# A change to a kernel

A Trainium2 kernel in raw Bass. Each change is traced through the code before it is run; then its result is given, and at the end why.

## The inputs

From the reference program:

~~~python
D_MODEL = 1024
BATCH = 1
SEQ = 512
DEPTH = 1
CHUNK = 64
MIX_WIDTH = D_MODEL
LRU_WIDTH = MIX_WIDTH // 2
ATT_WIDTH = MIX_WIDTH - LRU_WIDTH
LRU_BLOCKS = 8
LRU_BLOCK_W = LRU_WIDTH // LRU_BLOCKS
CONV_W = 4
LRU_C = 8.0
ATT_HEADS = 8
ATT_HEAD_DIM = ATT_WIDTH // ATT_HEADS
Q_BLOCK = 128
D_FF = -(-8 * D_MODEL // (3 * 256)) * 256
IN_COLS = 2 * LRU_WIDTH + 3 * ATT_WIDTH
EPS = 1e-6
GRID_W = 64
HEAD_DIM = 64
NA_HEADS = 8
NA_KH_MAX = 8
NA_KW = 16
NA_QBLK = 16
NA_BAND = 2 * NA_KW
NA_W = NA_HEADS * HEAD_DIM
GQA_HEADS = 8
GQA_KV_HEADS = 2
GQA_QBLK = 128
ROPE_THETA = 10000.0
GQA_Q_W = GQA_HEADS * HEAD_DIM
GQA_KV_W = GQA_KV_HEADS * HEAD_DIM
MEM_TOKENS = 256
MEM_HEADS = 4
MEM_HEAD_DIM = 128
MEM_W = MEM_HEADS * MEM_HEAD_DIM
N_BRANCH = 3
BRANCH_WIDTH = 512
GATE_W = N_BRANCH * D_MODEL
IN_W = 3 * NA_W + GQA_Q_W + 2 * GQA_KV_W + MEM_W + GATE_W
N_EXPERTS = 16
EC_CAPACITY_FACTOR = 2
D_FF_EXPERT = 1024
LN_EPS = 1e-5
RMS_EPS = 1e-6
NEG_INF = -1e30
def setup_inputs(seed=0):
    out = dict(first_inputs(seed))
    for name, value in second_inputs(seed + 1).items():
        if name != "x":
            out[name + "_2"] = value
    return out
def setup_inputs(seed=0):
    import zlib
    import numpy as np
    out = dict(_drawn_inputs(seed))
    spreads = {}
    factors = {'b_rg': 8.0,
     'b_ig': 8.0,
     'b_gate_2': 8.0,
     'na_rpb_2': 28.167,
     'gqa_q_gain_2': 8.0,
     'gqa_k_gain_2': 8.0,
     'ln2_b_2': 2.751}
    for name, (base, spread) in spreads.items():
        noise = np.random.default_rng([zlib.crc32(name.encode()), seed]).standard_normal(out[name].shape)
        drawn = base * np.exp(spread * noise) if base else spread * noise
        out[name] = __import__('jax').numpy.asarray(drawn.astype(out[name].dtype))
    for name, factor in factors.items():
        out[name] = (out[name] * factor).astype(out[name].dtype)
    return out
~~~

## The kernel

This version passes the check below. Parts that the changes do not touch are left out, as marked.

~~~python
from contextlib import ExitStack
import numpy as np
import concourse.bass as bass
from concourse import mybir
P = 128
S = 512
D = 1024
KT = D // P
TT = S // P
UC = 256
DFF = 2816
E = 16
# ... lines 13 to 21 left out
ALPHA = 2.0 ** 0.25
# ... lines 23 to 28 left out
AX = mybir.AxisListType.X
C_ID, C_LT, C_NEG, C_NAM, C_ONE, C_TC = 0, 128, 256, 384, 480, 608
# ... lines 31 to 33 left out
V_GMIX, V_GFFN, V_CW, V_CB, V_BRG, V_BIG, V_LAM, V_GLRU, V_GATT, V_BG, V_GQ = 0, 8, 16, 32, 36, 40, 44, 48, 52, 56, 80
V_N = 80 + 128
V_GFIN = V_N
class Step:
    def __init__(self, kind, counts, after=None, kw=None, dst=None, src=None,
# ... lines 39 to 41 left out
                 att=None, h=0, half=0, n=0, hs=(), qt=(), nkt=(), a=None):
        self.kind, self.counts, self.after, self.kw, self.dst, self.src = kind, counts, after, kw, dst, src
        self.u, self.w, self.c0, self.K, self.mode, self.evac = u, w, c0, K, mode, evac
        self.nt, self.row0, self.who, self.r0 = nt, row0, who, r0
        self.dh, self.dl, self.nf, self.T, self.scale = dh, dl, nf, T, scale
        self.perm, self.f32, self.const, self.n0 = perm, f32, const, n0
        self.d, self.grow, self.rows = d, grow, rows
        self.k0, self.cols = k0, cols
        self.att, self.h, self.half, self.n, self.qt, self.nkt, self.a = att, h, half, n, qt, nkt, a
# ... lines 51 to 53 left out
    at = {}
    for st in plan:
        st.at = dict(at)
        for s, n in st.counts.items():
            at[s] = at.get(s, 0) + n
        st.end = dict(at)
    return at
def build(nc, x, w_in, w_out, w_ffn_in, w_ffn_out, mem, w_in2, w_memkv, w_branch, w_out2, w_router,
# ... lines 62 to 64 left out
    def at(name, kb, shape, dt=F32):
        return nc.alloc_sbuf_tensor_at(name, shape, dt, offset=base + int(kb * 1024), align_bytes=32)
# ... lines 67 to 82 left out
    LC = at("LC", 80.5, [P, 4, S])
    LI = at("LI", 88.5, [P, 4, S])
    YL_ = at("YL_", 80.5, [P, 4, S])
    SE = at("SE", 64, [P, 2, 2, S])
# ... lines 87 to 93 stand in the diff
    TMP = at("TMP", 189.5, [P, 4, S])
    VN = at("VN", 72, [P, TT, 512])
    GQT = at("GQT", 88, [P, TT, 512])
    R0 = 96.5
# ... lines 98 to 119 left out
    LNC = at("LNC", 180.9375, [P, 2, KT])
    GT = [at(f"GT{i}", kb, [P, 2, 2, S]) for i, kb in enumerate((72, 88, R0 + 40))]
    MG = at("MG", R0 + 48, [P, KT, S])
    X = at("X", 160.5, [P, TT, D])
    ONCE.update({n: [X[:, 2 * i + h, :] for h in range(2)] for i, n in enumerate(IN_X)})
    B48 = at("B48", 160.5, [P, 8, 8, 48])
    CST = at("CST", 176.5, [P, C_N1])
    VEC = at("VEC", 180, [P, V_N + KT])
    ST = at("ST", 181, [P, 128])
# ... lines 129 to 168 left out
    ps = [ctx.enter_context(nc.psum_tensor(f"bank{i}", [P, 512], F32)) for i in range(8)]
    LIN, SB, TR, PV = ps[0:3], ps[3:5], ps[5:7], ps[7]
# ... lines 171 to 174 left out
    TX8 = [TR[0], TR[1], SB[0], SB[1], LIN[1], LIN[2], LIN[0], TR[0]]
    ones = CST[:, C_ONE:C_ONE + P]
    def vec(c, n=1):
        return VEC[:, c:c + n]
# ... lines 179 to 185 stand in the diff
    consts_in, vec_in, mem_in, rows_in, b48_in, xre_in, out_in, bd_in, bd0, moe_in = (
        sem(n) for n in "consts_in vec_in mem_in rows_in b48_in xre_in out_in bd_in bd0 moe_in".split())
    xd = nc.dram_tensor("x_saved", (S, D), F32, kind="Internal").ap().rearrange("(t p) d -> p t d", p=P)
    win_rpb = nc.dram_tensor("win_rpb", (16, 120, 48), F32, kind="Internal").ap()
# ... lines 190 to 195 left out
    def wait(e, name, values, less=0):
        v = values.get(name, 0) - less
        if v > 0:
            e.wait_ge(s[name], v)
# ... lines 200 to 203 left out
    def add(kind, counts, **kw):
        st = Step(kind, counts, **kw)
        plan.append(st)
        return st
    def unit(w, c0, K, mode, evac, dst=None, src="x", nt=S, row0=0, k0=0, split=0, **kw):
# ... lines 209 to 222 left out
        if split:
            counts.update(res=split, evA=sh[:split].count("act"), evD=sh[:split].count("dve"))
        st = add("unit", counts, u=len(units), w=w, c0=c0, K=K, mode=mode, evac=evac, dst=dst, src=src,
                 nt=nt, row0=row0, who=sh, r0=len(results), k0=k0, cols=512 if mode == "wide" else UC, kw=kw)
        units.append(st)
        take_banks(st)
        st.now = range(split or nres)
        return st
    def rest(st, now=None):
# ... lines 232 to 239 left out
    def in_parts(*args, parts, **kw):
        made = []
        def part(i):
            return lambda: rest(made[0], range(i, i + 1)) if i else made.append(unit(*args, split=1, **kw))
        return [part(i) for i in range(parts)]
# ... lines 245 to 250 left out
    def tx(src, dh, dl, nf, T, scale=None, perm=False, f32=False, const=1.0, **kw):
        st = add("tx", dict(tx_ps=nf, tx_hi=nf, tx_lo=0 if f32 else nf), src=src, dh=dh, dl=dl, nf=nf,
                 T=T, scale=scale, perm=perm, f32=f32, const=const, n0=len(txs), kw=kw)
        txs.extend([st] * nf)
        return st
    def rms(src, dst, d, grow=None, **kw):
        return add("rms", dict(sd=TT, rc=TT, nrm=TT), src=src, dst=dst, d=d, grow=grow, kw=kw)
    atts = []
    def attention(kind, heads, halves, fill, after):
        n = heads * halves
        mine = []
        narrow.append(True)
        def s_step(i):
            h, half = divmod(i, halves)
            if kind == "stick":
                half = halves - 1 - half
            a = add("S", dict(qk=2), att=kind, h=h, half=half, n=len(atts), after=after(i), r0=len(results))
            a.counts.update(dict(e_ab=2) if kind == "stick" else dict(mx=2))
            if kind != "mem":
                a.hs, a.qt = [2 * h, 2 * h + 1], [half, half]
            else:
                a.hs, a.qt = [h, h], [2 * half, 2 * half + 1]
            a.nkt = [half + 1] * 2 if kind == "stick" else [4, 4] if kind == "gqa" else [2, 2]
            a.keyed = keyed[i // 8] if kind == "stick" else nak0 if kind == "na" and i < 8 else a.after
            mine.append(a)
            atts.append(a)
        def w_step(i):
            add("W", dict(p=2), a=mine[i])
        def x_step(i):
            add("X", dict(p=2), a=mine[i])
        def n_step(i):
            mine[i].norm = add("N", dict(rcp=1, pn=1), a=mine[i])
        def fill_step(i):
            for f in fill.get(i, ()):
                f()
        def t_step(i):
            add("T", dict(tr=1), a=mine[i])
# ... lines 288 to 294 stand in the diff
            for f, lag in turn:
                if f is fill_step or 0 <= i - lag < n:
                    f(i - lag)
        narrow.clear()
        return mine[-1].o
# ... lines 300 to 306 left out
    tx(XN, XH, XL, KT, TT, scale=V_GMIX, feeds="x", by_token=True)
    for j in range(2):
        unit(win, UC * j, KT, "F", "copy", dst=lambda r, j=j: LX[:, 2 * j + r, 3:])
        if j == 0:
            lxu = plan[-1]
            tx(MEMT[:, :, 0:4 * P], MH[:, 0:4, :], ML[:, 0:4, :], 4, 2, landed=(mem_in, 16), feeds="m")
            add("conv", dict(conv=1), after=lxu, half=0)
            add("lprep", dict(lexp=1, lgl=1))
    add("conv", dict(conv=1), after=plan[-1], half=1)
# ... lines 316 to 326 left out
    def queries(j, now=True):
        return made((win, 1024 + UC * j, KT, "F", "scaled"), dict(dst=lambda r: QT[:, 2 * j + r, :], scale=0.125), now)
# ... lines 329 to 335 left out
    add("lroot", dict(lsq=2, lin=1), after=lgu)
# ... lines 337 to 342 left out
    def norm_sum():
        st = add("lnorm", dict(res=1, evA=1, lrs=1), after=qkv[1], who=["act"], r0=len(results))
        take_banks(st)
    def out_half(j, h, unit=unit, **kw):
        return unit(w_out[0], 512 * j, 4, "wide", "accX", src=("xl", "ya")[h], row0=512 * h, part=h, **kw)
# ... lines 348 to 350 left out
    fill = {0: [q1[0]], 1: [q1[1]], 2: [k1[0]], 3: [lambda: keyed.append(k1[1]())], 4: [v1[0]],
            5: [lambda: qkv.append(v1[1]())],
            6: [lambda: add("lsquare", dict(ysq=1), after=qkv[1]), lambda: add("lsum", dict(ysm=1)), memk(0)],
            7: [lambda: add("lsplit", dict(yhi=4, ylo=4), after=qkv[1])], 8: [memk(1), norm_sum],
# ... lines 355 to 364 stand in the diff
    for f0, nf in ((0, 8), (8, 8), (16, 6)):
        for f in range(f0, f0 + nf):
            unit(w_ffn_in[0], P * f, KT, "F", "ffn", f=f - f0)
        for k0 in (0, 4):
            for j in range(2):
                last = f0 + k0 + 4 >= 22 and j == 1
                made = unit(w_ffn_out[0], 512 * j, min(4, nf - k0), "wide", "accX", src="a", k0=k0,
                            row0=P * (f0 + k0), later=max(0, nf - k0 - 4), split=2 * last, lows_later=last)
# ... lines 373 to 375 left out
    fin = rms(X, XN, D, after=plan[-1], out=True)
    mem_last = memv(1)()
    txx = tx(XN, XH, XL, KT, TT, scale=V_GFIN, feeds="x")
    def naq(j):
        return (win2, UC * j, KT, "F", "naq"), dict(dst=lambda r: QT[:, 2 * j + r, :])
    def nak(j, evac="copy"):
        return (win2, 512 + UC * j, KT, "F", evac), dict(dst=lambda r: KTT[:, 2 * j + r, :], scale=1.0)
    def nav(j):
        return (win2, 1024 + UC * j, KT, "T", "copy"), dict(dst=lambda r: VN[:, 2 * r:2 * r + 2, UC * j:UC * j + UC])
    def gqm(j):
        return (win2, 2304 + UC * j, KT, "F", "scaled"), dict(dst=lambda r: QM[:, 2 * j + r, :], scale=float(P) ** -0.5)
# ... lines 387 to 395 left out
    def pieces_of(*parts):
        return [f for args, kw in parts for f in in_two(*args, **kw)]
# ... lines 398 to 400 left out
    for j in range(2):
        unit(win2, 1536 + UC * j, KT, "T", "copy", dst=lambda r, j=j: GQT[:, 2 * r:2 * r + 2, UC * j:UC * j + UC])
        if j == 0:
            add("grow", dict(grown=TT))
            save = add("save", dict(saved=16))
            bias = add("bias", {})
    kvu = [unit(win2, 2048, KT, "T", "copy", dst=lambda r: KVT[:, 2 * r:2 * r + 2, :], split=1)]
    def rope_tile(t):
        add("rope", dict(rope=1, rxn=1, rope_p=1), half=t, after=kvu[t // 2])
# ... lines 410 to 435 left out
    tx(GQT, QG, None, 4, TT, f32=True, const=0.125, loose=True)
# ... lines 437 to 467 left out
    total = number(plan)
    res_shares = []
    a = d = 0
    for st, r in results:
# ... lines 472 to 476 left out
    for st in txs:
# ... lines 478 to 508 left out
    for a in atts:
# ... lines 510 to 522 left out
    def score_bank_free(e, a, j):
# ... lines 524 to 528 left out
        if q is not None:
            b = atts[q // 2]
            name = {"stick": "e_ab", "na": "mx"}.get(b.att)
# ... lines 532 to 541 left out
    def features(a):
        if a.att == "stick":
            q = slice(a.qt[0] * P, a.qt[0] * P + P)
            return PV[:, 0:P], YAH[:, a.h, q], YAL[:, a.h, q]
        hi, lo = (YH3, YL3) if a.att == "gqa" else (YH2, YL2)
        if a.att == "mem":
            q = slice(2 * a.half * P, 2 * a.half * P + 2 * P)
            return PV[:, 0:2 * P], hi[:, a.h, q], lo[:, a.h, q]
        if a.att == "gqa":
            q = slice(a.half * P, a.half * P + P)
# ... lines 552 to 557 stand in the diff
                RT[:, 2, :].rearrange("p (i h c) -> p i h c", i=2, h=10))
    def rotate(engine, link, t, two, i, factors, op):
        xn = rope_views()[0]
        for n, col in enumerate(factors):
            f = CST[:, col + 32 * t:col + 32 * t + 32].unsqueeze(1).to_broadcast([P, 10, 32])
# ... lines 563 to 572 left out
    row1_ps, spread1, row_ps, spread, resid, whole = (sem(n) for n in "row1_ps spread1 row_ps spread resid whole".split())
    (used, oht, ssr, gth, xsc, su, hm, tp, hc, yh, yl, sct, acc) = (
        sem(n) for n in "used oht ssr gth xsc su hm tp hc yh yl sct acc".split())
    GU = [LIN[0], LIN[1], LIN[2], PV]
    YB = [[LIN[2], PV] if g % 2 else SB for g in range(E // 2)]
    FB = [LIN[0:2], [LIN[2], PV], TR, SB]
# ... lines 579 to 597 left out
    def experts_sp(sp):
# ... lines 599 to 603 left out
        def load(n):
# ... lines 605 to 608 left out
            for h in range(2):
                if n == AFTER_LOGITS and h:
                    sp.wait_ge(s["lg2"], 1)
                sp.dma_start(ONCE[n][h][:, :], src[:, 1024 * h:1024 * h + 1024]).then_inc(once_in[n], 16)
        wait(sp, "pv", total)
        for r in (2, 3, 4, 8, 9, 10):
            load(ringed[r])
        wait(sp, "ms_hi", total)
        wait(sp, "ms_lo", total)
        for r in (5, 6, 7):
            load(ringed[r])
        wait(sp, "w_lo", total)
        for r in (0, 1):
            load(ringed[r])
        wait(sp, "res", total)
        for n in (*ringed[RS - 2:RS], 15, 34, 38, AFTER_LOGITS):
            load(n)
        sp.wait_ge(s["x2l"], TT)
        sp.wait_ge(s["xt_ps"], KT)
# ... lines 628 to 654 left out
    def experts_pool(pool, link):
# ... lines 656 to 667 left out
        for i, t in enumerate(FIN):
            pool.wait_ge(s["x2h"], TT + i + 1)
            nc.gpsimd.tensor_tensor(X2L[:, t, :], X[:, t, :], X2H[:, t, :].bitcast(F32),
                                    ALU.subtract).then_inc(s["x2l"], 1)
        pool.wait_ge(spread, 4)
        for i, t, n in ((1, 0, 1), (2, 3, 1), (3, 2, 2)):
            pool.wait_ge(s["ftn"], i)
            for h in range(n):
                c = slice(D // n * h, D // n * (h + 1))
                nc.gpsimd.tensor_tensor(X[:, t, c], X[:, t, c], LN2R[:, 1, c], ALU.add).then_inc(s["fnr"], 1)
    def experts_act(act, chain):
        A = nc.scalar.activation
        act.preload_act_table_set("exp_and_others")
        wait(act, "pv", total)
        act.dma_start(IOTA[:, :], consts[:, C_IOTA:C_IOTA + S]).then_inc(moe_in, 16)
        act.wait_ge(lnc_in, 32)
        for k in range(0, KT, 2):
            act.wait_ge(s["xt_ps"], k + 1)
            A(X2T[:, k, :], TX8[k][:, :], ACT.Identity, scale=LNC[:, 0, k:k + 1],
              bias=LNC[:, 1, k:k + 1]).then_inc(s["xtA"], 1)
        act.wait_ge(s["lgp"], 1)
        A(LGP[:, :], PV[:, :], ACT.Copy).then_inc(s["lgc"], 1)
        act.wait_ge(s["lgs"], 1)
        A(LGT[:, :, :], LGT[:, :, :], ACT.Exp).then_inc(s["afp"], 1)
        for t in range(EARLY, TT):
            if t < TT - 1:
                act.wait_ge(s["t1A"], t + 1)
            else:
                act.wait_ge(s["t1D"], 1)
            A(X2H[:, t, :], X[:, t, :], ACT.Copy).then_inc(s["x2h"], 1)
        act.wait_ge(s["af"], 1)
        A(RTOK[:, :, 1:1 + E], LGT[:, :, :], ACT.Copy).then_inc(s["rtok"], 1)
        for c in (0, 33):
            A(RTOK[:, :, c:c + 1], CST[:, C_TC:C_TC + TT].unsqueeze(2), ACT.Copy).then_inc(s["rtok"], 1)
        A(LTR[:, :], CST[:, C_LT:C_LT + P], ACT.Identity, scale=-1.0,
          bias=CST[:, C_ONE:C_ONE + 1]).then_inc(s["rtok"], 1)
        A(ONR[:, :], ones, ACT.Copy).then_inc(s["rtok"], 1)
        def outputs(g):
            act.wait_ge(s["colg"], g // 2 + 1)
# ... lines 707 to 709 left out
            for h in range(2):
                if g == LAST:
                    act.wait_ge(row_half, h + 1)
                A(dst[:, 512 * h:512 * h + 512], YB[g][h][:, :], ACT.Copy, scale=GCOL[:, g:g + 1]).then_inc(yh, 1)
        def residual_rows(q):
            act.wait_ge(row1_ps, q + 1)
            A(LN1R[:, q // 2, 512 * (q % 2):512 * (q % 2) + 512], LIN[q % 2][:, :], ACT.Copy,
              scale=ALPHA).then_inc(spread1, 1)
# ... lines 718 to 720 left out
        def tokens(p, batches):
            for d in (2 * j + i for j in batches for i in range(2)):
                act.wait_ge(gth, KT * p + d + 1)
                bank = SB[d % 2][:, 0:QE * CAP]
                A(XS[p % 2][:, d, :, :], bank.rearrange("p (e c) -> p e c", e=QE), ACT.Identity,
                  scale=LNC[:, 0, d:d + 1], bias=LNC[:, 1, d:d + 1]).then_inc(xsc, 1)
# ... lines 727 to 738 left out
        for kind, g in todo:
# ... lines 740 to 755 left out
            if g == LAST:
                A(IDR[:, :], ident, ACT.Copy)
                for t in FIN:
                    act.wait_ge(whole, t + 1)
                    A(X2H[:, t, :], X[:, t, :], ACT.Copy).then_inc(s["x2h"], 1)
# ... lines 761 to 764 left out
        def root(t):
            act.wait_ge(s["fms"], (0, 3, 1).index(t) + 1)
            A(ST[:, 4 + t:5 + t], ST[:, 97 + 2 * t:98 + 2 * t], ACT.Sqrt,
              bias=CST[:, C_EPS5:C_EPS5 + 1]).then_inc(s["fsd"], 1)
        def scaled(t, turn):
            act.wait_ge(fct, turn)
            A(X[:, t, :], X[:, t, :], ACT.Copy, scale=ST[:, 8 + t:9 + t]).then_inc(s["ftn"], 1)
# ... lines 772 to 782 left out
        A(ST[:, 6:7], square[:, 2:3], ACT.Sqrt, scale=1.0 / D, bias=CST[:, C_EPS5:C_EPS5 + 1]).then_inc(s["fsd"], 1)
# ... lines 784 to 788 left out
    def experts_dve(dve, chain):
        V, link = nc.vector, chain.link
        for k in range(1, KT, 2):
            dve.wait_ge(s["xt_ps"], k + 1)
            V.tensor_scalar(X2T[:, k, :], TX8[k][:, :], LNC[:, 0, k:k + 1], LNC[:, 1, k:k + 1], ALU.mult,
                            ALU.add).then_inc(s["xtD"], 1)
        dve.wait_ge(s["lg2"], 1)
        lg = LIN[0][:, 0:TT * E].rearrange("p (t e) -> p t e", e=E)
        link(V.tensor_reduce(ST[:, 0:4], lg, AX, ALU.max))
        V.tensor_tensor(LGT[:, :, :], lg, ST[:, 0:4].unsqueeze(2).to_broadcast([P, TT, E]),
                        ALU.subtract).then_inc(s["lgs"], 1)
        dve.wait_ge(s["afp"], 1)
        link(V.tensor_reduce(ST[:, 4:8], LGT[:, :, :], AX, ALU.add))
        link(V.reciprocal(ST[:, 8:12], ST[:, 4:8]))
        V.tensor_tensor(LGT[:, :, :], LGT[:, :, :], ST[:, 8:12].unsqueeze(2).to_broadcast([P, TT, E]),
                        ALU.mult).then_inc(s["af"], 1)
        dve.wait_ge(s["ixp"], 1)
# ... lines 806 to 814 left out
        V.tensor_reduce(THR[:, :], VMX[:, :], AX, ALU.min).then_inc(s["top"], 1)
        dve.wait_ge(s["rtok"], 1)
        V.tensor_tensor(RTOK[:, :, 1 + E:1 + 2 * E], LGT[:, :, :], RTOK[:, :, 1:1 + E].bitcast(F32),
                        ALU.subtract).then_inc(s["rtok"], 1)
        dve.wait_ge(s["ixp"], 2)
        least = LIN[1][:, 0:E].unsqueeze(1).to_broadcast([P, TT, E])
        V.tensor_tensor(CHO[:, 0], LGT[:, :, :], least, ALU.is_gt)
        V.tensor_tensor(CHO[:, 1], LGT[:, :, :], least, ALU.is_equal).then_inc(s["top"], 1)
        dve.wait_ge(s["ixp"], 3)
# ... lines 824 to 833 left out
        def slot_columns(p):
            dve.wait_ge(s["cols"], p + 1)
# ... lines 836 to 843 left out
            ins.then_inc(s["colg"], 1)
            dve.wait_ge(s["colg"], p + 1)
# ... lines 846 to 868 left out
        for idx, (kind, x) in enumerate(todo):
# ... lines 870 to 890 left out
        def moments(t):
# ... lines 892 to 895 left out
            V.bn_aggr(ST[:, 96 + 2 * t:98 + 2 * t],
                      ST[:, 48 + 12 * t:60 + 12 * t].rearrange("p (i c) -> p i c", i=2)).then_inc(s["fms"], 1)
            dve.wait_ge(s["fms"], (0, 3, 1).index(t) + 1)
        def centred(t, turn):
# ... lines 900 to 905 left out
            dve.wait_ge(s["fsd"], turn)
# ... lines 907 to 915 left out
        for h in range(2):
            c = slice(512 * h, 512 * h + 512)
            V.scalar_tensor_tensor(X[:, 1, c], FB[1][h][:, :], ST[:, 9:10], LN2R[:, 1, c],
                                   ALU.mult, ALU.add).then_inc(s["fnrm"], 1)
    def experts_pe(pe):
        T = nc.tensor
        for name in ("o", "p", "ptA", "ptD", "tx_hi", "tx_lo"):
            wait(pe, name, total)
        def transposed(k, t):
            return T.transpose(TX8[k][:, t * P:t * P + P], X[:, t, k * P:k * P + P], ident)
        def features_made(k):
            pe.wait_ge(s["xtD" if k % 2 else "xtA"], k // 2 + 1)
        for t in range(TT - 1):
            pe.wait_ge(s["t1A"], t + 1)
            for k in range(4):
                transposed(k, t)
        for name in ("evA", "evD"):
            wait(pe, name, total)
# ... lines 934 to 936 left out
        pe.wait_ge(s["t1D"], 1)
        for k in range(KT - 1):
            transposed(k, TT - 1).then_inc(s["xt_ps"], 1)
# ... lines 940 to 942 left out
        ins.then_inc(s["xt_ps"], 1)
        pe.wait_ge(s["wrp"], 1)
# ... lines 945 to 948 left out
        ins.then_inc(s["lgp"], 1)
        pe.wait_ge(s["lgc"], 1)
        for t in range(TT):
            ins = T.matmul(LIN[0][:, E * t:E * t + E], LGP[:, t * P:t * P + P], SEL[:, :], start=True, stop=True)
        ins.then_inc(s["lg2"], 1)
        pe.wait_ge(s["af"], 1)
# ... lines 955 to 957 left out
        ins.then_inc(s["ixp"], 1)
        pe.wait_ge(s["x2h"], 1)
        for _ in range(29):
            T.matmul(LIN[0][:, :], X2H[:, 0, 0:P], X2H[:, 0, 0:S], start=True, stop=True)
        pe.wait_ge(s["top"], 1)
        T.transpose(LIN[1][:, 0:E], THR[0:E, :].to_broadcast([E, P]), ident[0:E, 0:E]).then_inc(s["ixp"], 1)
        pe.wait_ge(s["rtok"], 6)
        pe.wait_ge(s["top"], 2)
# ... lines 966 to 974 left out
        ins.then_inc(s["ixp"], 1)
        for _ in range(5):
            T.matmul(LIN[0][:, :], X2H[:, 0, 0:P], X2H[:, 0, 0:S], start=True, stop=True)
        pe.wait_ge(s["x2l"], TT)
# ... lines 979 to 992 left out
        def columns(p, scattered):
# ... lines 994 to 999 left out
            ins.then_inc(s["cols"], 1)
        def scatter(g, k):
# ... lines 1002 to 1006 left out
            if k == 1:
                pe.wait_ge(s["colg"], min(g // 2 + 2, QUADS) if g > 1 else 1)
# ... lines 1009 to 1012 left out
        def residual(t):
            pe.wait_ge(s["x2h"], TT + FIN.index(t) + 1)
            pe.wait_ge(s["x2l"], TT + FIN.index(t) + 1)
# ... lines 1016 to 1093 left out
        for n, (kind, x, c) in enumerate(order):
# ... lines 1095 to 1173 left out
        for st in plan:
# ... lines 1175 to 1197 left out
    def _(pool):
# ... lines 1199 to 1217 left out
        for st in plan:
# ... lines 1219 to 1221 left out
            elif st.kind == "save":
                wait(pool, "grown", st.at)
                pool.dma_start(xd, X[:, :, :]).then_inc(s["saved"], 16)
# ... lines 1225 to 1227 left out
            elif st.kind == "band":
                wait(pool, "evA", st.at)
                wait(pool, "evD", st.at)
                cols = slice(256 * st.half, 256 * st.half + 256)
                bs = (0, 8, 24, 32)[st.h]
                for b in range(2):
                    for a in range(2):
                        pool.dma_start(VB[(2 * b + a) * 32:(2 * b + a) * 32 + 32, st.h, :, cols],
                                       VN[a * 64 + bs:a * 64 + bs + 32, b::2, cols]).then_inc(s[f"band{st.half}"], 16)
# ... lines 1237 to 1243 left out
            elif st is router:
                pool.wait_ge(s["wrp"], 1)
                for t in range(TT):
                    if t == EARLY:
                        pool.wait_ge(s["af"], 1)
                    pool.wait_ge(s["x2h"], t + 1)
                    nc.gpsimd.tensor_tensor(X2L[:, t, :], X[:, t, :], X2H[:, t, :].bitcast(F32),
                                            ALU.subtract).then_inc(s["x2l"], 1)
                experts_pool(pool, pool_chain.link)
            elif st is bias:
                wait(pool, "saved", st.at)
# ... lines 1255 to 1258 left out
            elif st.kind == "N":
                a, c = st.a, 24 + 2 * (st.a.n % 2)
                pool.wait_ge(s["rcp"], st.end["rcp"])
# ... lines 1262 to 1264 left out
                ins.then_inc(s["pn"], 1)
    @block.scalar
    def _(act):
        chain = Chain(act, "act_chain")
        link = chain.link
        A = nc.scalar.activation
# ... lines 1271 to 1274 left out
        eps6, eps5, one = CST[:, C_EPS6:C_EPS6 + 1], CST[:, C_EPS5:C_EPS5 + 1], CST[:, C_ONE:C_ONE + 1]
# ... lines 1276 to 1288 left out
        def evacuate(st, now):
            if st.evac == "gate" and st.kw["g"] == 1 and st.kw["j"] < 2:
                act.wait_ge(s["band1"], 16 * 4 * 4)
# ... lines 1292 to 1295 left out
            for r in now.now:
# ... lines 1297 to 1307 left out
                elif st.evac == "gate":
                    wait(act, "evD", now.at)
                    ins = A(gate_home(st.kw["g"], st.kw["j"])[:, r, :], bank[:, :], ACT.Tanh, scale=0.5,
                            bias=vec(V_BG + 8 * st.kw["g"] + 2 * st.kw["j"] + r))
# ... lines 1312 to 1330 left out
        def exponentials(a):
            n = a.n
            if n >= 2:
                act.wait_ge(s["tr"], n - 1)
                wait(act, "rcp", a.at, 1)
# ... lines 1336 to 1342 left out
        for st in plan:
# ... lines 1344 to 1349 left out
            elif k == "tx":
                for f in range(st.nf):
# ... lines 1352 to 1355 left out
                    scale = st.const if st.scale is None else vec(st.scale + f)
                    A(dst, src, ACT.Copy, scale=scale).then_inc(s["tx_hi"], 1)
# ... lines 1358 to 1360 left out
            elif k == "rms" and "ready" in st.kw:
                for t in range(TT):
# ... lines 1363 to 1366 left out
                    A(ST[:, 4 + t:5 + t], ST[:, t:t + 1], ACT.Sqrt, scale=1.0 / st.d, bias=eps6).then_inc(s["sd"], 1)
                split_hi(0)
                act.wait_ge(vec_in, 16)
            elif k == "rms":
# ... lines 1371 to 1373 left out
                for t in range(TT):
# ... lines 1375 to 1378 left out
                    A(ST[:, 4 + t:5 + t], ST[:, t:t + 1], ACT.Sqrt, scale=1.0 / st.d, bias=eps6).then_inc(s["sd"], 1)
            elif k == "ln":
                for t in range(TT):
                    act.wait_ge(s["ms"], st.at.get("ms", 0) + t + 1)
                    A(ST[:, 4 + t:5 + t], ST[:, 97 + 2 * t:98 + 2 * t], ACT.Sqrt,
                      bias=CST[:, C_EPS5:C_EPS5 + 1]).then_inc(s["sd"], 1)
                    if t < TT - 1:
                        act.wait_ge(s["rc"], st.at.get("rc", 0) + t + 1)
                        A(X[:, t, :], X[:, t, :], ACT.Identity, scale=ST[:, 8 + t:9 + t],
                          bias=ST[:, 12 + t:13 + t]).then_inc(s["t1A"], 1)
                    if t < EARLY:
                        act.wait_ge(s["t1A"], t + 1)
                        A(X2H[:, t, :], X[:, t, :], ACT.Copy).then_inc(s["x2h"], 1)
            elif k == "ahead":
                split_hi(st.u)
            elif k == "lgate":
                for c in range(4):
                    for w, dst in enumerate((LR, LI)):
                        act.wait_ge(s["gmm"], 2 * c + w + 1)
                        A(dst[:, c, :], (SB, TR)[c % 2][w][:, :], ACT.Sigmoid,
                          bias=vec((V_BRG, V_BIG)[w] + c)).then_inc(s["sig"], 1)
            elif k == "lprep":
                link(A(ST[:, 32:36], vec(V_LAM, 4), ACT.Abs))
                link(A(ST[:, 32:36], ST[:, 32:36], ACT.Exp, scale=-1.0))
                link(A(ST[:, 36:40], vec(V_LAM, 4), ACT.Relu, scale=-1.0))
                A(ST[:, 32:36], ST[:, 32:36], ACT.Ln, bias=one).then_inc(s["lexp"], 1)
            elif k == "ldecay":
# ... lines 1406 to 1408 left out
                for c in range(4):
                    A(LTH[:, c, :], LR[:, c, :], ACT.Tanh, scale=ST[:, 40 + c:41 + c])
                for c in range(4):
                    ins = A(LR[:, c, :], LR[:, c, :], ACT.Exp, scale=ST[:, 44 + c:45 + c])
                ins.then_inc(s["lt"], 1)
            elif k == "lroot":
                wait(act, "evA", st.after.end)
                wait(act, "evD", st.after.end)
                A(LG[:, :, :], LG[:, :, :], ACT.Gelu_apprx_tanh).then_inc(s["lsq"], 1)
                act.wait_ge(s["lm2"], 1)
                A(LTH[:, :, :], LTH[:, :, :], ACT.Sqrt).then_inc(s["lsq"], 1)
            elif k == "lsquare":
                act.wait_ge(s["lrec"], 1)
                wait(act, "res", st.after.end)
                A(YSQ[:, :, :], YL_[:, :, :], ACT.Square).then_inc(s["ysq"], 1)
            elif k == "lnorm":
                act.wait_ge(s["res"], st.r0 + 1)
                A(ST[:, 32:36], LIN[lin_of[st.r0]][:, 0:TT], ACT.Sqrt, scale=1.0 / 512, bias=eps6).then_inc(s["evA"], 1)
                act.preload_act_table_set("sigmoid_and_others")
            elif k == "lsplit":
                wait(act, "res", st.after.end)
                for c in range(4):
                    A(XH[:, c, :], YL_[:, c, :], ACT.Copy, scale=vec(V_GLRU + c)).then_inc(s["yhi"], 1)
            elif k == "rope":
                act.wait_ge(s["rms_q"], st.half + 1)
                A(ST[:, 114:124], ST[:, 104:114], ACT.Sqrt, bias=eps6).then_inc(s["rsd_q"], 1)
            elif k == "sigset":
                act.preload_act_table_set("sigmoid_and_others")
            elif k == "S" and st.att == "stick":
# ... lines 1438 to 1440 left out
            elif k == "C":
                act.wait_ge(s["tr"], st.a.n + 1)
                if st.a.n:
                    act.wait_ge(s["pv"], st.a.n)
                for o, i in pieces(st.a, 0):
# ... lines 1446 to 1457 stand in the diff
                act.wait_ge(s["pv"], st.a.n + 1)
                if st.a.att == "mem":
                    wait(act, "res", b0_last.end)
                A(hi, src, ACT.Copy).then_inc(s["ohi"], 1)
            elif k == "msplit":
                wait(act, "evD", st.at)
                wait(act, "res", st.at)
                for f in range(st.n0, st.n0 + st.n):
                    A(XH[:, f, :], MG[:, f, :], ACT.Copy, scale=0.5).then_inc(s["ms_hi"], 1)
        experts_act(act, chain)
    @block.vector
    def _(dve):
        chain = Chain(dve, "dve_chain")
        link = chain.link
        V = nc.vector
        begun = set()
        def split_lo(u):
# ... lines 1475 to 1477 left out
            n = units[u].K * units[u].cols
# ... lines 1479 to 1486 left out
        def evacuate(st, now):
            for r in now.now:
# ... lines 1489 to 1493 left out
                if st.evac in ("accX", "mixX"):
                    xs = X[:, r, st.c0:st.c0 + st.cols]
# ... lines 1496 to 1503 left out
                elif st.evac == "accX":
                    dve.wait_ge(s["evD"], st.at["evD"])
                    if "part" in st.kw:
                        dve.wait_ge(s["rat" if st.kw["part"] else "lrs"], 1)
# ... lines 1508 to 1561 left out
        def maxima(a):
            n, v = a.n, [0, 0]
            for i in range(0 if a.att == "na" else 2, 3):
                for j in range(2):
                    c = 2 * (n % 2) + j
                    src = SN[:, n % 2, j, :] if a.att == "na" else score_bank(a, j)[:, :a.nkt[j] * P]
                    sn, cb = SN[:, n % 2, j, :].rearrange("p (r w) -> p r w", r=8), a.qt[j]
                    if i == (0 if a.att == "na" else 2):
# ... lines 1570 to 1582 left out
                    else:
                        V.tensor_reduce(ST[:, 16 + c:17 + c], src, AX, ALU.max, negate=True).then_inc(s["mx"], 1)
                        continue
                    v[j] = chain.sign(ins)
        def output(a):
            n = a.n
            src, hi, lo = features(a)
            dve.wait_ge(s["ohi"], a.o.end["ohi"])
# ... lines 1591 to 1596 stand in the diff
            n = st.a.n
            c = 2 * (n % 2)
            dve.wait_ge(s["p"], 2 * n + 2)
            wait(dve, "pn", st.at, 1)
            V.reciprocal(ST[:, 24 + c:26 + c], ST[:, 20 + c:22 + c]).then_inc(s["rcp"], 1)
        def rope(st):
            H = 10
            xn, t12, _ = rope_views()
            wait(dve, "evA", st.after.end)
            wait(dve, "evD", st.after.end)
# ... lines 1607 to 1613 left out
            link(V.tensor_reduce(ST[:, 104:114], xn, AX, ALU.add))
# ... lines 1615 to 1627 left out
        for st in plan:
# ... lines 1629 to 1675 left out
            elif k == "ln":
# ... lines 1677 to 1679 left out
                V.tensor_scalar(X[:, TT - 1, :], X[:, TT - 1, :], ST[:, 102:103], ST[:, 11:12],
                                ALU.subtract, ALU.mult).then_inc(s["t1D"], 1)
# ... lines 1682 to 1684 left out
                V.tensor_copy(WR[:, :, 0:E], wr_rows).then_inc(s["wrp"], 1)
                dve.wait_ge(lnc_in, 32)
            elif k == "conv":
                wait(dve, "evA", st.after.end)
                wait(dve, "evD", st.after.end)
# ... lines 1690 to 1726 left out
                dve.wait_ge(s["ysq"], 1)
                link(V.tensor_tensor(YSQ[:, 0:2, :], YSQ[:, 0:2, :], YSQ[:, 2:4, :], ALU.add))
                V.tensor_tensor(YSQ[:, 0, :], YSQ[:, 0, :], YSQ[:, 1, :], ALU.add).then_inc(s["ysm"], 1)
            elif k == "lnorm":
# ... lines 1731 to 1739 stand in the diff
                for c in range(4):
                    dve.wait_ge(s["yhi"], c + 1)
                    V.scalar_tensor_tensor(XL[:, c, :], YL_[:, c, :], vec(V_GLRU + c), XH[:, c, :].bitcast(F32),
                                           ALU.mult, ALU.subtract).then_inc(s["ylo"], 1)
            elif k == "W":
                weights(st.a)
            elif k == "S" and st.att != "stick":
                maxima(st)
            elif k == "C" and st.counts["ptD"]:
                dve.wait_ge(s["tr"], st.a.n + 1)
                if st.a.n:
                    dve.wait_ge(s["pv"], st.a.n)
# ... lines 1752 to 1754 left out
            elif k == "O":
# ... lines 1756 to 1758 left out
            elif k == "msplit":
                for f in range(st.n0, st.n0 + st.n):
                    wait(dve, "ms_hi", st.at, st.n0 - f - 1)
                    V.scalar_tensor_tensor(XL[:, f, :], MG[:, f, :], 0.5, XH[:, f, :].bitcast(F32),
                                           ALU.mult, ALU.subtract).then_inc(s["ms_lo"], 1)
        experts_dve(dve, chain)
    @block.tensor
    def _(pe):
        T = nc.tensor
        pe.wait_ge(consts_in, 32)
        def product(st, now):
            XHs, XLs = SRC[st.src]
            wh, wl = (w[:, st.u % 2, :st.K * st.cols].rearrange("p (k c) -> p k c", c=st.cols) for w in (WH, WL))
# ... lines 1772 to 1779 left out
            if st.src == "ya":
                wait(pe, "o", stick_last.end)
# ... lines 1782 to 1795 left out
            if st.u >= mix_first:
                wait(pe, "ms_lo", st.at, st.kw["later"])
# ... lines 1798 to 1837 left out
        def qk(a, j):
# ... lines 1839 to 1841 left out
            qc = slice(a.qt[j] * P, a.qt[j] * P + P)
            if a.att == "stick":
                return QT[b:b + 64, h2, qc], KTT[b:b + 64, h2, 0:a.nkt[j] * P]
            if a.att == "na":
                bs = (0, 8, 24, 32)[a.qt[j]]
                return QT[b:b + 64, h2, qc], KTT[b:b + 64, h2, :].rearrange("p (r c) -> p r c", r=8)[:, :, bs:bs + 32]
            if a.att == "gqa":
                return QG[b:b + 64, h2, qc], KG[b:b + 64, h // 4, :]
            return QM[:, h, qc], MKT[:, h, :]
        def scores(a, j):
            q, kk = qk(a, j)
            o = score_bank(a, j)[:, 0:a.nkt[j] * P]
            if a.att == "na":
# ... lines 1855 to 1864 stand in the diff
                return VT[:, kt, 64 * h:64 * h + 64]
            if a.att == "na":
                return VB[:, a.qt[j], kt, 64 * h:64 * h + 64]
            if a.att == "gqa":
                return KVT[:, kt, 128 + 64 * (h // 4):192 + 64 * (h // 4)]
            return MV[:, kt, P * h:P * h + P]
        for st in plan:
# ... lines 1872 to 1919 left out
            elif k == "lnorm":
                pe.wait_ge(s["ysm"], 1)
                bank_free(pe, st, st.r0)
                for t in range(TT):
# ... lines 1924 to 1932 stand in the diff
                wait(pe, "tx_hi", st.keyed.end)
                for name in ("sig", "tx_hi", "tx_lo"):
                    wait(pe, name, st.at)
                scores(st, 0)
                scores(st, 1)
            elif k == "T":
                pe.wait_ge(s["p"], 2 * st.a.n + 2)
                if st.a.att != "stick":
                    pe.wait_ge(s["pn"], st.a.norm.end["pn"])
# ... lines 1942 to 1946 left out
                ins.then_inc(s["tr"], 1)
            elif k == "O":
                a = st.a
                for name in ("band0", "band1", "evA", "evD"):
# ... lines 1951 to 1956 stand in the diff
                    if a.att == "mem":
                        ins = T.matmul(PV[:, 0:2 * P], values(a, 0, kt), PT[:, kt, 0:2 * P], start=first, stop=last)
                        continue
# ... lines 1960 to 1967 stand in the diff
def _constants():
    c = np.zeros((P, C_N), np.float32)
    row, col = np.arange(P)[:, None], np.arange(P)[None, :]
    c[:, C_ID:C_ID + P] = row == col
    c[:, C_LT:C_LT + P] = col < row
# ... lines 1973 to 1984 left out
    for at, f in ((C_COS, np.cos), (C_SIN, np.sin)):
# ... lines 1986 to 1988 left out
def kernel(**inputs):
# ... lines 1990 to 1992 left out
    def cols(v):
        return v.reshape(-1, P).T
    conv = a["conv_w"][0].reshape(4, 4, P).transpose(2, 1, 0).reshape(P, 16)
    vecs = np.concatenate(
        [cols(a["norm_mix"]), cols(a["norm_ffn"]), conv, cols(a["conv_b"]), cols(a["b_rg"]), cols(a["b_ig"]),
         cols(a["lru_lambda"]), cols(a["norm_lru_out"]), cols(a["norm_att_out"]), cols(a["b_gate_2"]),
# ... lines 1999 to 2008 left out
    args = {k: nc.dram_tensor(k, v.shape, F32, kind="ExternalInput").ap() for k, v in arrays.items()}
    args["out"] = nc.dram_tensor("out", (1, S, D), F32, kind="ExternalOutput").ap()
    build(nc, **args)
    return _run(nc, [arrays], core_ids=[0]).results[0]["out"]
~~~

## The check

Each version is built for the chip and then run in the instruction-level simulator with its race detector on. The run must end, and the outputs must be finite and agree with the reference within bounds. A version can fail by a data race, a semaphore race, a deadlock, NaN or inf, wrong values, a read of memory that it has not written, or a refusal by the build. The simulator fills memory that was never written with NaN and refuses most reads of bytes that still belong to an earlier tile. The race detector takes semaphore waits and drains, with what follows from them, as order. Queue order serves between TensorE's matmuls and transposes, except in the row-tile case below; on another engine it does not order a compute instruction's write after an earlier compute instruction's read, whatever the distance. It also counts as data races, when nothing orders them, two engines on one PSUM bank and 32-partition quadrant, reads included; two matmuls from different row tiles of one tiling mode into one bank and quadrant; and two Pool instructions in which different Q7 cores both read or both write the same 16 partitions, the cores being counted from each operand's start partition. A wait on an engine's compute instruction covers its earlier compute instructions. Most reads of SBUF or PSUM bytes last written under another tensor's name are refused, padding included.

## Change 1, to the kernel above

~~~diff
--- before.py
+++ after.py
@@ -87,7 +87,8 @@
     SK = at("SK", 72, [P, 2, 2, S])
     SC = at("SC", 201.5, [P, 2, S + 1])
     MSK = at("MSK", 205.5625, [P, S])
-    SQ = at("SQ", 80, [P, P])
+    SQ = at("SQ", 185.5, [P, 2, P])
+    SQA = at("SQA", 186.5, [P, TT, P])
     YAL = at("YAL", 88.5, [P, 4, S], F32R)
     YH2 = at("YH2", 64, [P, 4, S], F32R)
     YL2 = at("YL2", 80, [P, 4, S], F32R)
@@ -179,7 +180,7 @@
     raw_in = [sem(f"raw_in{i}") for i in range(2)]
     names = """w_hi w_lo res evA evD act_hi act_lo tx_ps tx_hi tx_lo ms sd rc nrm conv gmm sig ysm w0_hi w0_lo
                lexp lgl lt lm2 lsq lin lrec ysq yn yhi ylo grown qk mx e_ab msk p tr ptA ptD pv o rope rxn rope_p
-               ms_hi ms_lo saved band0 band1 x2h x2l lgp lgs afp af top ixp rtok cols colg rcp pn ohi t1A t1D wrp xt_ps xtA xtD lgc lg2 sq ass rat lrs asq arc fms fsd fnr ftn fnrm""".split()
+               ms_hi ms_lo saved band0 band1 x2h x2l lgp lgs afp af top ixp rtok cols colg rcp pn ohi t1A t1D wrp xt_ps xtA xtD lgc lg2 sq ass rat lrs sqa arc fms fsd fnr ftn fnrm""".split()
     names.extend(["rms_q", "rsd_q"])
     s = {n: sem(n) for n in names}
     x_in = [sem(f"x_in{t}") for t in range(TT)]
@@ -288,7 +289,8 @@
         def c_step(i):
             mine[i].c = add("C", dict(ptA=1, ptD=int(mine[i].nkt[1] > 2)), a=mine[i])
         def o_step(i):
-            mine[i].o = add("O", dict(pv=1, o=1, ohi=1, sq=int(kind == "stick")), a=mine[i])
+            mine[i].o = add("O", dict(pv=1, o=1, ohi=1, sq=int(kind == "stick"),
+                                                sqa=int(kind == "stick" and mine[i].h > 0)), a=mine[i])
         turn = (((s_step, 0), (w_step, 0), (t_step, 1), (c_step, 1), (o_step, 2), (fill_step, 0)) if kind == "stick" else
                 ((s_step, 0), (o_step, 3), (t_step, 2), (c_step, 2), (x_step, 0), (n_step, 1), (fill_step, 0)))
         for i in range(n + max(lag for _, lag in turn)):
@@ -355,10 +357,13 @@
             **dict(zip((9, 10, 12, 13, 14, 15, 16, 17),
                        ([f] for j in range(2) for f in out_half(j, 0, in_parts, parts=TT))))}
     stick_last = attention("stick", 4, 4, fill, lambda i: qkv[i // 8])
-    add("asum", dict(ass=1, asq=1, arc=1, rat=1), after=stick_last)
     add("gains", {})
-    for j in range(2):
-        out_half(j, 1)
+    ya = [f for j in range(2) for f in out_half(j, 1, in_parts, parts=TT)]
+    add("asum", dict(arc=1, rat=1), after=stick_last)
+    ya[0]()
+    add("token_sums", dict(ass=1))
+    for f in ya[1:]:
+        f()
     rms(X, XN, D, after=plan[-1])
     memv(0)()
     tx(XN, XH, XL, KT, TT, scale=V_GFFN, feeds="x")
@@ -552,6 +557,8 @@
             return PV[:, 0:P], hi[:, a.h, q], lo[:, a.h, q]
         hi, lo = (v[:, a.h, :].rearrange("p (r b c) -> p b c r", r=8, b=4)[:, a.half] for v in (hi, lo))
         return PV[:, 0:P].rearrange("p (c r) -> p c r", c=16), hi, lo
+    def square_home(a):
+        return SQA[:, a.qt[0], :] if a.h == 0 else SQ[:, a.n % 2, :]
     def rope_views():
         return (RT[:, 0, :].rearrange("p (h c) -> p h c", h=10),
                 RT[:, 1, :].rearrange("p (i h c) -> p i h c", i=2, h=10),
@@ -1446,12 +1453,14 @@
                     ins = A(o, i, ACT.Copy)
                 ins.then_inc(s["ptA"], 1)
             elif k == "asum":
-                act.wait_ge(s["asq"], 1)
-                A(ST[:, 36:40], ST[:, 124:128], ACT.Sqrt, scale=1.0 / 512, bias=eps6).then_inc(s["arc"], 1)
+                act.wait_ge(s["ass"], 1)
+                A(ST[:, 36:40], PV[:, 256:256 + TT], ACT.Sqrt, scale=1.0 / 512, bias=eps6).then_inc(s["arc"], 1)
             elif k == "O" and st.a.att == "stick":
                 src, hi, _ = features(st.a)
                 act.wait_ge(s["pv"], st.a.n + 1)
-                A(SQ[:, :], src, ACT.Square).then_inc(s["sq"], 1)
+                if st.a.n >= 6:
+                    act.wait_ge(s["sqa"], st.a.n - 5)
+                A(square_home(st.a), src, ACT.Square).then_inc(s["sq"], 1)
                 A(hi, src, ACT.Copy, scale=vec(V_GATT + st.a.h)).then_inc(s["ohi"], 1)
             elif k == "O":
                 src, hi, _ = features(st.a)
@@ -1591,6 +1600,12 @@
             if a.att == "stick":
                 V.scalar_tensor_tensor(lo, src, vec(V_GATT + a.h), hi.bitcast(F32), ALU.mult,
                                        ALU.subtract).then_inc(s["o"], 1)
+                if a.h:
+                    dve.wait_ge(s["sq"], n + 1)
+                    if n > 4:
+                        dve.wait_ge(s["sqa"], n - 4)
+                    total = SQA[:, a.qt[0], :]
+                    V.tensor_tensor(total, total, square_home(a), ALU.add).then_inc(s["sqa"], 1)
                 return
             V.tensor_tensor(lo, src, hi.bitcast(F32), ALU.subtract).then_inc(s["o"], 1)
         def reciprocals(st):
@@ -1731,9 +1746,6 @@
                 wait(dve, "evA", st.end)
                 V.reciprocal(ST[:, 32:36], ST[:, 32:36]).then_inc(s["lrs"], 1)
             elif k == "asum":
-                dve.wait_ge(s["ass"], 1)
-                V.tensor_reduce(ST[:, 124:128], PV[:, 256:272].rearrange("p (h t) -> p t h", h=4), AX,
-                                ALU.add).then_inc(s["asq"], 1)
                 dve.wait_ge(s["arc"], 1)
                 V.reciprocal(ST[:, 36:40], ST[:, 36:40]).then_inc(s["rat"], 1)
             elif k == "lsplit":
@@ -1855,10 +1867,6 @@
                 o = o.rearrange("p (r c) -> p r c", r=8)
             score_bank_free(pe, a, j)
             T.matmul(o, q, kk, start=True, stop=True).then_inc(s["qk"], 1)
-        def square_sum(a):
-            c = 256 + 4 * a.h + a.qt[0]
-            pe.wait_ge(s["sq"], a.n + 1)
-            return T.matmul(PV[:, c:c + 1], SQ[:, :], ones[:, 0:1], start=True, stop=True)
         def values(a, j, kt):
             h = a.hs[j]
             if a.att == "stick":
@@ -1924,9 +1932,11 @@
                     ins = T.matmul(LIN[lin_of[st.r0]][:, t:t + 1], YSQ[:, 0, t * P:t * P + P], ones[:, 0:1],
                                    start=True, stop=True)
                 ins.then_inc(s["res"], 1)
-            elif k == "asum":
-                wait(pe, "o", st.at)
-                square_sum(atts[15]).then_inc(s["ass"], 1)
+            elif k == "token_sums":
+                wait(pe, "sqa", st.at)
+                for t in range(TT):
+                    ins = T.matmul(PV[:, 256 + t:257 + t], SQA[:, t, :], ones[:, 0:1], start=True, stop=True)
+                ins.then_inc(s["ass"], 1)
             elif k == "S":
                 wait(pe, "evA", st.keyed.end)
                 wait(pe, "evD", st.keyed.end)
@@ -1951,6 +1961,7 @@
                     wait(pe, name, a.after.end)
                 wait(pe, "ptA", a.c.end)
                 wait(pe, "ptD", a.c.end)
+                wait(pe, "sq", st.at)
                 wait(pe, "o", st.at)
                 for kt in range(a.nkt[0]):
                     first, last = kt == 0, kt == a.nkt[0] - 1
@@ -1960,8 +1971,6 @@
                     for j in range(2):
                         ins = T.matmul(PV[64 * j:64 * j + 64, 0:P], values(a, j, kt), PT[:, kt, j * P:j * P + P],
                                        start=first, stop=last)
-                if a.att == "stick" and a.n:
-                    ins = square_sum(atts[a.n - 1])
                 ins.then_inc(s["pv"], 1)
         experts_pe(pe)
     ctx.close()
~~~

### Trace

1. The diff, hunk by hunk.
   - SBUF: `SQ` moves from 80 KiB `[P, P]` to 185.5 KiB `[P, 2, P]`. `SQA` is new at 186.5 KiB, `[P, TT, P]`.
   - Semaphores: `asq` goes and `sqa` comes. Stick "O" steps with `h > 0` count `sqa=1`.
   - Plan: "gains" moves ahead of "asum". The `ya` units are cut into parts, and "token_sums" follows `ya[0]()`.
   - `square_home` picks SQA for head pair 0, otherwise `SQ[n % 2]`.
   - ACT: "asum" takes the root of `PV[:, 256:260]`, and Square gains a wait on `sqa`.
   - DVE: an add into SQA is new, and the `tensor_reduce` in "asum" goes.
   - PE: `square_sum` goes, "token_sums" does four matmuls, and "O" waits on `sq`.

2. Index run for the stick attention, with 4 heads and 4 halves. `h, half = divmod(i, 4)` and `half = 3 - half`. n=0 gives h=0, qt=3; n=3 gives qt=0; n=4 gives h=1, qt=3; n=15 gives h=3, qt=0. Squares n=0..3 fill SQA[3], [2], [1], [0]. n=4 goes to SQ[0], n=5 to SQ[1], n=6 to SQ[0], n=15 to SQ[1]. Each of the four SQA slices is written by ACT before any add reads it, so no NaN fill is read.

3. Can ACT overwrite an SQ slot that DVE still reads? n=4 and n=5 are first uses. n=6 waits `sqa >= 1`, which the n=4 add supplies. n=9 waits 4, supplied by n=7, the last reader of SQ[1]. n=15 waits 10, supplied by n=13. The wait names the exact reader each time.

4. DVE add. For n=4 it waits `sq >= 5`, so the squares of n=0 and n=4 are complete. For n=5 it waits `sq >= 6` and `sqa >= 1`. For n=8 it waits `sqa >= 4`, which covers the n=4 write of SQA[3]. For n=15 it waits `sqa >= 11`, everything up to n=14. Both inputs and the output are fp32 SBUF tensors starting at partition 0, so the different-quadrant input hazard does not arise. The local name `total` hides the outer one only inside `output`, whose printed lines do not read the outer one.

5. Does the `sqa` count agree? 12 steps have h > 0, so the final value is 12. "token_sums" waits on `sqa` at `st.at`, which is 12. Only DVE increments it, each add after a wait for the previous one, so no wait can be met by a different increment.

6. The arithmetic. `features` gives `PV[:, 0:P]` as features by tokens. SQA[t] holds the sum over four head pairs of the squares for token tile t. `T.matmul(PV[:, 256 + t:257 + t], SQA[:, t, :], ones[:, 0:1])` sums over feature partitions and puts tokens on partitions. That is 512 features, and ACT divides by 512 and adds eps. Before, 16 columns were reduced over h to the same four. The values agree apart from rounding.

7. PV bank, which was shared by `square_sum` before. PE for O(n) waits on `o` and `sq` at n. DVE increments `o` after waiting on `ohi`, and ACT's Square precedes its `ohi` copy. Both readers are finished before the next write. At "token_sums", `sqa >= 12` covers DVE's earlier n=15 instructions, and through its `ohi` wait ACT's too. The removed `wait(pe, "o", st.at)` is therefore replaced. Each `start=True` clears bits over the whole bank, but every one of the four matmuls is a complete group, and the data in other columns stays. ACT reads only after `ass`, raised by the last matmul, and matmuls complete in order, as the Trainium skill's TensorE page states.

8. Can PE overwrite PV while ACT reads columns 256 to 259? The parts after `ya[0]` use banks chosen by `take_banks`, whose lines are left out. If PV were in that set, the bank bookkeeping would matter. The printed lines show evacuation banks taken through `LIN[lin_of[...]]` for "lnorm", and nothing puts the output parts on PV. The next printed writer of PV is a later attention "O", whose scores rest on results that come after `rat`.

9. Deadlock check. ACT at "asum" waits for `ass`, DVE waits for `arc`, and PE reaches "token_sums" only after the `ya[0]` product. That product waits for `o` at `stick_last.end`, which DVE gives before "asum". It also needs its weights split by ACT and DVE. Is that split issued before "asum"? `product` reads `WH[:, st.u % 2]`, a double buffer, and the fill unit at 14 precedes. The splitting lines are left out, so the exact step is unseen. A two-slot scheme with "ahead" steps points to a split during the preceding unit, at fills 14 to 17. One part makes one result, so its bank needs only evacuations earlier in the plan. No cycle appears in the printed lines.

10. Evacuation of `ya[0]`: DVE waits `rat >= 1`, raised by its own "asum" reciprocal, earlier in its stream. The two engines pass "asum" once PE has issued the token sums.

11. Parts. `out_half(j, 1, in_parts, parts=TT)` returns four callables, as the fill entries do for part 0. Arguments are bound at the call, so j is right. `ya[0]` and `ya[4]` create units, and the others call `rest` for results 1 to 3. Order j=0 then j=1 is kept. `rms(..., after=plan[-1])` now gets a rest step; `number` sets `.end` on every step, and that end covers all eight results.

12. Placement. SQ occupies 185.5 to 186.5 and SQA 186.5 to 188.5. Printed neighbours: VEC ends at 180.84, LNC at 181.0, ST at 181.5, TMP starts at 189.5. SC, at 201.5, and MSK are clear. The tensors between 181.5 and 189.5 are in left-out lines. An LRU buffer such as `YSQ`, written at fill 6, or a later rope or score buffer could share the bytes. Nothing printed shows an owner live from n=0 to "token_sums". Leaving 80 KiB makes the old slot free and harms nobody.

13. Weighing. The riskiest new access is ACT's reuse of SQ[n % 2] against the DVE add, and `act.wait_ge(s["sqa"], st.a.n - 5)` closes it. Next is the PV overwrite by the token sums, closed by `wait(pe, "sqa", st.at)`. What remains is unseen: the owners of 185.5 to 188.5 KiB and the weight-split step. No fault follows from the printed lines, so the forecast is that the version passes.

Verdict before the run: it passes the check (chance of passing: 75 in 100).

### Result

The version passed the check. It also gave the right result on a Trainium2 chip.

## Why change 1 passed

A near version deadlocked:

~~~text
DeadlockException: Deadlock detected!
simulate(): machine quiescent with 43 timeline(s) still parked — deadlock:
  core 0 I-1556: parked on SemWait { wait: SyncWait { sync_type: semaphore, id: 104, ant_name: Some("res"), wait_mode: sem_ge_imm, wait_value: Some(37), wait_reg: None }, receive_overhead_ns: 8 }
  core 0 I-232: parked on SemWait { wait: SyncWait { sync_type: semaphore, id: 103, ant_name: Some("w_lo"), wait_mode: sem_ge_imm, wait_value: Some(17), wait_reg: None }, receive_overhead_ns: 0 }
  core 0 I-3318: parked on SemWait { wait: SyncWait { sync_type: semaphore, id: 176, ant_name: Some("rat"), wait_mode: sem_ge_imm, wait_value: Some(1), wait_reg: None }, receive_overhead_ns: 7 }
[cut]
~~~

From that version to this one:

~~~diff
--- before.py
+++ after.py
@@ -360,6 +360,7 @@
     add("gains", {})
     ya = [f for j in range(2) for f in out_half(j, 1, in_parts, parts=TT)]
+    add("asum", dict(arc=1, rat=1), after=stick_last)
     ya[0]()
-    add("asum", dict(ass=1, arc=1, rat=1), after=stick_last)
+    add("token_sums", dict(ass=1))
     for f in ya[1:]:
         f()
@@ -1932,5 +1933,5 @@
                                    start=True, stop=True)
                 ins.then_inc(s["res"], 1)
-            elif k == "asum":
+            elif k == "token_sums":
                 wait(pe, "sqa", st.at)
                 for t in range(TT):
~~~

The easiest place to break was the order of "asum" against the first part of the second output half. That part's DVE evacuation runs `dve.wait_ge(s["rat" if st.kw["part"] else "lrs"], 1)`, and only DVE raises `rat`, in the "asum" reciprocal. The line `add("asum", dict(arc=1, rat=1), after=stick_last)` before `ya[0]()` puts that reciprocal ahead of the evacuation in DVE's stream. DVE then waits for `arc`, ACT for `ass`, and PE gives `ass` in "token_sums", after the `ya[0]` product. The printed lines do not show that product waiting for "asum" or any later DVE step; its weight-split lines are left out, and the pass shows they do not close a cycle in the simulator.

The near version added `ya[0]()` first. DVE met the wait on `rat` before the reciprocal that raises it, so it waited on itself. The message agrees: I-3318 is parked on `rat` at 1. The waits on `res` at 37 and `w_lo` at 17 are likely consequences; the message names neither engine nor pair. Splitting "token_sums" off lets PE keep its sums after the product while DVE and ACT take "asum" before it. The deciding rule comes from the code: each engine walks `plan` in order, and a wait cannot be met by a later instruction of its own engine. The version also gave the right result on the chip.

The trace in hindsight. Step 10 decided it: `rat` is "raised by its own "asum" reciprocal, earlier in its stream", which is what the near version lacked. Step 9 supplied the other half, the chain `arc`, `ass`, product. Step 13 ranks SQ reuse and PV overwrite as riskiest and leaves out the `rat` order, though steps 9 and 10 had closed it.

Step 8 (banks from `take_banks`), step 9 (weight split "at fills 14 to 17") and step 12 (owners of 185.5 to 188.5 KiB) rested on left-out lines. The pass settles these doubts for the simulator, and the right chip result agrees; the exact split step remains unseen.

To carry over. When a plan step that several engines share is moved or split, check in each engine's own stream that whatever raises a semaphore stands before that engine's wait on it, then follow the cross-engine chain.
